# A change to a kernel

A Trainium2 kernel in Tile. Each change is traced through the code before it is run; then its result is given, and at the end why.

## The inputs

From the reference program:

~~~python
D_MODEL = 1024
BATCH = 1
SEQ = 512
DEPTH = 1
NSA_HEADS = 8
NSA_KV_HEADS = 2
NSA_GROUP = NSA_HEADS // NSA_KV_HEADS
NSA_HEAD_DIM = 128
CMP_BLOCK = 32
CMP_STRIDE = 16
CMP_HIDDEN = 256
SEL_BLOCK = 64
SEL_TOPK = 16
WINDOW = 512
NSA_Q_BLOCK = 64
MLA_HEADS = 8
MLA_Q_RANK = 384
MLA_KV_RANK = 256
MLA_NOPE_DIM = 128
MLA_ROPE_DIM = 64
MLA_QK_DIM = MLA_NOPE_DIM + MLA_ROPE_DIM
MLA_V_DIM = 128
MLA_Q_BLOCK = 128
D_FF = 2816
CONV_WIDTH = 3
ROPE_THETA = 10000.0
NORM_EPS = 1e-6
NEG_INF = -1e30
SEL_FORCE = 1e9
W_NSA_Q = NSA_HEADS * NSA_HEAD_DIM
W_NSA_KV = NSA_KV_HEADS * NSA_HEAD_DIM
IN_SPLITS = (W_NSA_Q,
             W_NSA_KV, W_NSA_KV,
             W_NSA_KV, W_NSA_KV,
             W_NSA_KV, W_NSA_KV,
             3 * NSA_HEADS,
             MLA_Q_RANK, MLA_KV_RANK,
             MLA_ROPE_DIM,
             2 * D_MODEL)
IN_WIDTH = sum(IN_SPLITS)
IN_OFFSETS = tuple(int(v) for v in np.cumsum(IN_SPLITS)[:-1])
~~~

The reference program's inputs, by name, type and shape:

~~~text
x: float32 [1, 512, 1024]
c: float32 [1, 1024]
w_ada: float32 [1, 1024, 6144]
b_ada: float32 [1, 6144]
attn_norm: float32 [1, 1024]
ffn_norm: float32 [1, 1024]
w_in: float32 [1, 1024, 5336]
nsa_q_norm: float32 [1, 128]
nsa_kc_norm: float32 [1, 128]
nsa_ks_norm: float32 [1, 128]
nsa_kw_norm: float32 [1, 128]
cmp_k_pe: float32 [1, 32, 128]
cmp_k_w1: float32 [1, 4096, 256]
cmp_k_w2: float32 [1, 256, 128]
cmp_v_pe: float32 [1, 32, 128]
cmp_v_w1: float32 [1, 4096, 256]
cmp_v_w2: float32 [1, 256, 128]
mla_cq_norm: float32 [1, 384]
mla_ckv_norm: float32 [1, 256]
w_uq: float32 [1, 384, 1536]
w_ukv: float32 [1, 256, 2048]
mla_q_norm: float32 [1, 192]
mla_k_norm: float32 [1, 192]
w_o: float32 [1, 1024, 1024]
w_up: float32 [1, 1024, 5632]
w_conv: float32 [1, 3, 5632]
b_conv: float32 [1, 5632]
w_down: float32 [1, 2816, 1024]
~~~

## The kernel

This version passes the check below. Parts that the changes do not touch are left out, as marked.

~~~python
from contextlib import ExitStack
import numpy as np
import concourse.bass as bass
import concourse.tile as tile
from concourse import mybir
from concourse._compat import with_exitstack
from concourse.masks import make_identity
F32 = mybir.dt.float32
F32R = mybir.dt.float32r
BF16 = mybir.dt.bfloat16
AF = mybir.ActivationFunctionType
ALU = mybir.AluOpType
AX = mybir.AxisListType
P = 128
S = 512
D = 1024
NT = S // P
KD = D // P
HD = 128
EPS = 1e-6
NEG = -1e30
BIG_F = 3e38
DFF = 2816
NF = DFF // P
O_Q, O_KC, O_VC, O_KS, O_VS, O_KW, O_VW = 0, 1024, 1280, 1536, 1792, 2048, 2304
O_NG, O_CQ, O_CKV, O_KR, O_BG = 2560, 2584, 2968, 3224, 3288
QK = 192
TABW = 1665
RD = 64
LATE = (0, 1, 1, 1, 2, 2, 2, 3, 3, 4, 5, 6, 7, 8, 9, 9, 9)
X_ACT = ((0, 0, 1, 1), (1, 1, 1, 1))
# ... lines 32 to 38 left out
):
    nc = tc.nc
    vec, act, pool, pe = nc.vector, nc.scalar, nc.gpsimd, nc.tensor
    dma = nc.sync.dma_start
    dma2 = nc.gpsimd.dma_start
    const = ctx.enter_context(tc.tile_pool(name="const", bufs=1))
    big = ctx.enter_context(tc.tile_pool(name="big", bufs=1))
    wp = ctx.enter_context(tc.tile_pool(name="wp", bufs=1))
    pj = ctx.enter_context(tc.tile_pool(name="pj", bufs=1))
    sm = ctx.enter_context(tc.tile_pool(name="sm", bufs=4))
    ps = ctx.enter_context(tc.tile_pool(name="ps", bufs=2, space=bass.MemoryType.PSUM))
    W_PRIO = [-50]
    def priority(offset):
        def deco(fn):
            def run(*a, **k):
                with tc.high_priority(offset=offset()):
                    return fn(*a, **k)
            return run
        return deco
    BANKS = {"S": 2, "T": 2, "O": 1, "G": 2, "F": 1}
    def bank(tag):
        return ps.tile([P, 512], F32, name="ps" + tag, tag=tag, bufs=BANKS[tag])
    BIG = {"hT": 16, "U": 8, "KV": 6, "KS": 2, "cq": 10, "q": 4, "ml": 12}
    def slot(tag, name, dtype=F32):
        n = 544 if tag == "KS" else 512
        return big.tile([P, n], dtype, name=name, tag=tag, bufs=BIG[tag])
    def f(ap):
        return ap.bitcast(F32)
    def split(hi, lo, src):
        act.activation(hi, src, AF.Copy)
        vec.tensor_sub(lo, src, f(hi))
    def mm(o, lhsT, rhs, start, stop, pin=False):
        ins = pe.matmul(o, lhsT, rhs, start=start, stop=stop, skip_group_check=True)
        if pin:
            tc.keep_in_program_order(ins)
    def mm3(o, ah, al, bh, bl, start, stop, pin=False):
        mm(o, ah, bh, start, False, pin)
        mm(o, ah, bl, False, False, pin)
        mm(o, al, bh, False, stop, pin)
    def raw_unit():
        return wp.tile([P, 512], F32, name="wr", tag="wr", bufs=5)
    @priority(lambda: W_PRIO[0])
    def load_w(segs, k0, kk, raw=None, tag=None):
        n = sum(g[2] for g in segs)
        assert kk * n <= 512
        raw = raw_unit() if raw is None else raw
        if tag:
            wh, wl = slot(tag, "wh", F32R), slot(tag, "wl", F32R)
        else:
            wh = wp.tile([P, 512], F32R, name="wh", tag="wh", bufs=4)
            wl = wp.tile([P, 512], F32R, name="wl", tag="wl", bufs=4)
        rv, hv, lv = (a[:, :kk * n].rearrange("p (k n) -> p k n", k=kk) for a in (raw, wh, wl))
        at = 0
        for src, c0, m in segs:
            dma(rv[:, :, at:at + m],
                src[k0 * P:(k0 + kk) * P, c0:c0 + m].rearrange("(k p) n -> p k n", p=P))
            at += m
        split(wh[:, :kk * n], wl[:, :kk * n], raw[:, :kk * n])
        return hv, lv
    def gemv_step(acc, w, k, init):
        if k == 0 and init:
            vec.tensor_scalar(acc, w, csil[:, 0:1], None, op0=ALU.mult)
        else:
            vec.scalar_tensor_tensor(acc, w, csil[:, k:k + 1], acc, op0=ALU.mult, op1=ALU.add)
    def gemv(acc, c0, init, ks=range(KD)):
        for k in ks:
            w = raw_unit()
            dma(w, w_ada[k * P:(k + 1) * P, c0:c0 + 512])
            gemv_step(acc, w, k, init)
    def rstd(o, ss, n, shape):
        ms = sm.tile(list(shape), F32, name="ms", tag="ms")
        vec.tensor_scalar(ms, ss, 1.0 / n, EPS, op0=ALU.mult, op1=ALU.add)
        nh = neghalf[:shape[0]]
        nh = nh.to_broadcast(list(shape)) if len(shape) == 2 else nh.unsqueeze(2).to_broadcast(list(shape))
        pool.tensor_tensor(o, ms, nh, op=ALU.pow)
    ident = const.tile([P, P], F32, name="ident")
    make_identity(nc, ident)
    neghalf = const.tile([P, 1], F32, name="neghalf")
    vec.memset(neghalf, -0.5)
    one = pj.tile([P, 512], F32, name="one", tag="t1")[:, 0:P]
    vec.memset(one, 1.0)
    onesr = const.tile([P, P], F32R, name="onesr")
    vec.tensor_copy(onesr, one)
    ones = f(onesr)
    fold = const.tile([P, 64], F32, name="fold")
# ... lines 124 to 127 left out
    colA = const.tile([P, 64], F32, name="colA")
    colB = const.tile([P, 76], F32, name="colB")
    gcol = const.tile([P, 1], F32, name="gcol")
    qcol = const.tile([P, 1], F32, name="qcol")
    csil = const.tile([P, KD], F32, name="csil")
    cw = const.tile([P, 4, 2 * NF], F32, name="cw")
    pe_t = colB[:, 12:76]
    mA = const.tile([P, KD], F32, name="mA")
    mS = const.tile([P, KD], F32, name="mS")
    fA = const.tile([P, KD], F32, name="fA")
    fS = const.tile([P, KD], F32, name="fS")
    maskr = const.tile([P, 512], BF16, name="maskr")
    tabs = const.tile([P, TABW], F32, name="tabs")
    CT, ST = tabs[:, 0:512], tabs[:, 512:1024]
    mC = tabs[:, 1024:1280].rearrange("p (t d) -> p t d", t=NT)
    mSn = tabs[:, 1280:1536].rearrange("p (t d) -> p t d", t=NT)
    maskc = tabs[:, 1536:1664].rearrange("p (t n) -> p t n", t=NT)
    rowc = tabs[:, 1664:1665]
    rowg = const.tile([P, 384], F32, name="rowg")
    g_mk, g_mq = rowg[:, 0:RD], rowg[:, RD:2 * RD]
    g_k = rowg[:, P:3 * P].rearrange("p (a d) -> p a d", a=2)
    gates = const.tile([P, 24, NT], F32, name="gates")
    krr = const.tile([P, NT, RD], F32, name="krr")
    krp = const.tile([P, NT, 2, RD], F32, name="krp")
    sskr = const.tile([P, NT], F32, name="sskr")
    kch = const.tile([P, 64], F32R, name="kch")
    kcl = const.tile([P, 64], F32R, name="kcl")
    vc3 = const.tile([96, 2, HD], F32R, name="vc3")
    hTh, hTl = [], []
    cqT, ckvT = [], []
    def gemm256(segs, post, tag="G", side=None, per=0):
        lh, ll = hTh, hTl
        bs = [bank(tag), bank(tag)]
        for u in range(4):
            wh, wl = load_w(segs, 2 * u, 2)
            for kk in range(2):
                k = 2 * u + kk
                for t in range(NT):
                    ts = slice(t * P, (t + 1) * P)
                    mm3(bs[t // 2][:, (t % 2) * 256:(t % 2 + 1) * 256], lh[k][:, ts], ll[k][:, ts],
                        wh[:, kk, :], wl[:, kk, :], t % 2 == 0 and k == 0, k == KD - 1)
            for _ in range(per):
                next(side, None)
        for th in range(2):
            post(th, bs[th])
    def rope_2x2(b, th, gain, m, name, C_t, S_t):
        qg = pj.tile([P, 512], F32, name=name, tag="qg")
        vec.tensor_mul(qg.rearrange("p (t e) -> p t e", t=m), b.rearrange("p (t e) -> p t e", t=m), gain)
        a1 = pj.tile([P, 512], F32, name="a1", tag="t1")
        a2 = pj.tile([P, 512], F32, name="a2", tag="t2")
# ... lines 178 to 181 left out
        vec.tensor_tensor(
            a2.rearrange("p (t h x d) -> p t h x d", t=2, h=2, x=2),
            bass.AP(tensor=qg.tensor, offset=qg.offset + 64,
                    ap=[qg.ap[0], [256, 2], [128, 2], [-64, 2], [1, 64]]),
            bass.AP(tensor=sv.tensor, offset=sv.offset, ap=[sv.ap[0], [HD, 2], [0, 2], [64, 2], [1, 64]]),
            op=ALU.mult)
        vec.tensor_add(a1, a1, a2)
        return a1
    def sumsq(b, dst):
        n = b.shape[-1]
        sq = pj.tile([P, QK], F32, name="sq", tag="sqs")
        act.activation(sq[:, 0:n], b, AF.Square, accum_out=dst)
    KV = {}
    def kv_group(g, s1=None, s2=None, tag="G"):
        Kt = {}
        for br in range(2):
            tg = ("KS", "KV")[br]
            Kt[br] = (slot(tg, f"Kh{br}", F32R), slot(tg, f"Kl{br}", F32R))
        if g:
            act.activation(Kt[0][0][:, 0:32], f(kch[:, 32:64]), AF.Copy)
            act.activation(Kt[0][1][:, 0:32], f(kcl[:, 32:64]), AF.Copy)
        KV[g] = (Kt, [])
        tabl = []
        def post_k(th, b):
            if not tabl:
                for src in (rope_c, rope_s):
                    tt_ = raw_unit().rearrange("p (t d) -> p t d", t=NT)
                    dma(tt_, src)
                    tabl.append(tt_)
            s4 = sm.tile([P, 4], F32, name="s4")
            for i in range(4):
                sumsq(b[:, i * HD:(i + 1) * HD], s4[:, i:i + 1])
            r4 = sm.tile([P, 4], F32, name="r4")
# ... lines 215 to 217 left out
            kn = pj.tile([P, 512], F32, name="kn", tag="qg")
            vec.tensor_mul(kn.rearrange("p (a d) -> p a d", a=4), a.rearrange("p (a d) -> p a d", a=4),
                           r4.unsqueeze(2).to_broadcast([P, 4, HD]))
            tr = bank("F")
            for br in range(2):
                for tt in range(2):
                    pe.transpose(tr[:, (br * 2 + tt) * P:(br * 2 + tt + 1) * P],
                                 kn[:, (tt * 2 + br) * P:(tt * 2 + br + 1) * P], ident)
            for br in range(2):
                cs = slice(th * 256 + 32 * (1 - br), (th + 1) * 256 + 32 * (1 - br))
                split(Kt[br][0][:, cs], Kt[br][1][:, cs], tr[:, br * 256:(br + 1) * 256])
        gemm256([(w_in, O_KS + g * P, P), (w_in, O_KW + g * P, P)], post_k, tag, s1, 4 if s1 else 0)
        V = KV[g][1]
        def post_v(th, b):
            vh, vl = slot("KV", f"Vh{th}", F32R), slot("KV", f"Vl{th}", F32R)
            split(vh, vl, b)
            V.append((vh, vl))
        gemm256([(w_in, O_VS + g * P, P), (w_in, O_VW + g * P, P)], post_v, "G", s2, 4 if s2 else 0)
    NQ = {}
    def q_head(h):
# ... lines 238 to 243 left out
        qg = pj.tile([P, 512], F32, name="qgT", tag="qg")
        act.activation(qg, b, AF.Copy, scale=qcol)
        sq = pj.tile([P, 512], F32, name="sqT", tag="t1")
# ... lines 247 to 250 left out
        rq = sm.tile([P, NT], F32, name="rq", tag="rq")
        rstd(rq, sb[:, 0:NT], HD, [P, NT])
        a2 = pj.tile([P, 512], F32, name="a2", tag="t2")
        vec.tensor_mul(a2[0:64, :], qg[64:128, :], ST[64:128, :])
        vec.tensor_mul(a2[64:128, :], qg[0:64, :], ST[0:64, :])
        a1 = pj.tile([P, 512], F32, name="a1", tag="t1")
        vec.tensor_mul(a1, qg, CT)
        vec.tensor_add(a1, a1, a2)
        qh, ql = slot("q", "qh", F32R), slot("q", "ql", F32R)
        split(qh, ql, a1)
        nrq = sm.tile([P, NT], F32, name="nrq", tag="nrq")
        vec.tensor_scalar(nrq, rq, -1.0, None, op0=ALU.mult)
        NQ[h] = (qh, ql, rq, nrq)
    MQ = {}
    def mla_q_pair(p):
# ... lines 266 to 268 left out
        ss = sm.tile([P, 2, NT], F32, name="ssm", tag="ssm")
        rq = sm.tile([P, 2, NT], F32, name="rm", tag="rm")
        sl = [load_w([(w_uq, p * 384, 384)], k, 1) for k in range(3)]
        for th in range(2):
            qn = pj.tile([P, 2, 2, HD], F32, name="qn", tag="qn")
            qr = pj.tile([P, 2, 2, RD], F32, name="qr", tag="qr")
            for tt in range(2):
# ... lines 276 to 278 left out
                for k in range(3):
                    wh, wl = sl[k]
                    mm3(b[:, 0:384], cqT[k][0][:, ts], cqT[k][1][:, ts], wh[:, 0, :], wl[:, 0, :],
                        k == 0, k == 2)
                bv = b[:, 0:384].rearrange("p (h e) -> p h e", h=2)
                for h in range(2):
                    sumsq(bv[:, h, :], ss[:, h, t:t + 1])
                act.activation(qn[:, tt], bv[:, :, 0:HD], AF.Copy)
                vec.tensor_mul(qr[:, tt], bv[:, :, HD:QK], g_mq[:, None, :].to_broadcast([P, 2, RD]))
            a12 = pj.tile([P, 512], F32, name="a12", tag="t1")
            a1, a2 = a12[:, 0:256], a12[:, 256:512]
            cv = mC[:, 2 * th:2 * th + 2, :].unsqueeze(2).to_broadcast([P, 2, 2, RD])
            vec.tensor_tensor(a1.rearrange("p (t h d) -> p t h d", t=2, h=2), qr, cv, op=ALU.mult)
            sv = mSn[:, 2 * th:2 * th + 2, :]
            vec.tensor_tensor(
                a2.rearrange("p (t h x d) -> p t h x d", t=2, h=2, x=2),
                bass.AP(tensor=qr.tensor, offset=qr.offset + 32,
                        ap=[qr.ap[0], [128, 2], [64, 2], [-32, 2], [1, 32]]),
                bass.AP(tensor=sv.tensor, offset=sv.offset, ap=[sv.ap[0], [RD, 2], [0, 2], [32, 2], [1, 32]]),
                op=ALU.mult)
            a3 = pj.tile([P, 512], F32, name="a3", tag="t2")
            vec.tensor_tensor(a3.rearrange("p (a u d) -> p a u d", a=4, u=2),
                              a1.rearrange("p (a d) -> p a d", a=4).unsqueeze(2).to_broadcast([P, 4, 2, RD]),
                              a2.rearrange("p (a d) -> p a d", a=4).unsqueeze(2).to_broadcast([P, 4, 2, RD]), op=ALU.add)
            cs = slice(th * 256, (th + 1) * 256)
            tr = bank("F")
            for h in range(2):
                for tt in range(2):
                    pe.transpose(tr[:, (h * 2 + tt) * P:(h * 2 + tt + 1) * P], qn[:, tt, h, :], ident)
            for h in range(2):
                tv = tr[:, h * 256:(h + 1) * 256]
                act.activation(qnh[h][:, cs], tv, AF.Copy, scale=gcol)
                vec.scalar_tensor_tensor(qnl[h][:, cs], tv, gcol, f(qnh[h][:, cs]), op0=ALU.mult, op1=ALU.subtract)
            tr = bank("F")
            for h in range(2):
# ... lines 314 to 316 left out
            act.activation(qst[th], tr, AF.Copy)
            vec.tensor_sub(qst[th][RD:P], tr[RD:P], f(qst[th][RD:P]))
        rstd(rq.rearrange("p h t -> p (h t)"), ss.rearrange("p h t -> p (h t)"), QK, [P, 8])
        nrq = sm.tile([P, 2, NT], F32, name="nrm", tag="nrm")
        vec.tensor_scalar(nrq, rq, -1.0, None, op0=ALU.mult)
        MQ[p] = (qnh, qnl, qst, nrq)
    MK = {}
    def mla_kv(h):
        knh, knl = slot("ml", "knh", F32R), slot("ml", "knl", F32R)
        krh, krl = slot("ml", "krh", F32R), slot("ml", "krl", F32R)
        vh, vl = slot("ml", "vh", F32R), slot("ml", "vl", F32R)
        wh, wl = load_w([(w_ukv, h * 256, 256)], 0, 2)
        kraw = pj.tile([P, NT, HD], F32, name="kraw", tag="qn")
        ss = sm.tile([P, NT], F32, name="ssk", tag="ssk")
        for th in range(2):
            b = bank("G")
            for tt in range(2):
                t = 2 * th + tt
                ts = slice(t * P, (t + 1) * P)
                for k in range(2):
                    mm3(b[:, tt * 256:(tt + 1) * 256], ckvT[k][0][:, ts], ckvT[k][1][:, ts], wh[:, k, :], wl[:, k, :],
                        tt == 0 and k == 0, k == 1)
            bv = b.rearrange("p (t e) -> p t e", t=2)
            t2 = slice(2 * th, 2 * th + 2)
            for tt in range(2):
                sumsq(bv[:, tt, 0:HD], ss[:, 2 * th + tt:2 * th + tt + 1])
            act.activation(kraw[:, t2, :], bv[:, :, 0:HD], AF.Copy)
            v2 = slice(th * 256, (th + 1) * 256)
            split(vh[:, v2].rearrange("p (t d) -> p t d", t=2), vl[:, v2].rearrange("p (t d) -> p t d", t=2),
                  bv[:, :, HD:256])
        tot = sm.tile([P, NT], F32, name="tot", tag="tot")
        vec.tensor_add(tot, ss, sskr)
        rk = sm.tile([P, NT], F32, name="rk", tag="rk")
        rstd(rk, tot, QK, [P, NT])
        vec.tensor_mul(kraw, kraw, rk.unsqueeze(2).to_broadcast([P, NT, HD]))
        vec.tensor_tensor(krp, krr.unsqueeze(2).to_broadcast([P, NT, 2, RD]),
                          rk.unsqueeze(2).unsqueeze(3).to_broadcast([P, NT, 2, RD]), op=ALU.mult)
        tr = bank("F")
        for t in range(NT):
            pe.transpose(tr[:, t * P:(t + 1) * P], kraw[:, t, :], ident)
        split(knh, knl, tr)
        tr = bank("F")
        for t in range(NT):
            pe.transpose(tr[:, t * P:(t + 1) * P], krp[:, t].rearrange("p a d -> p (a d)"), ident)
        act.activation(krh, tr, AF.Copy)
        vec.tensor_sub(krl[0:RD], tr[0:RD], f(krh[0:RD]))
        MK[h] = (knh, knl, krh, krl, vh, vl)
    with tc.tile_pool(name="p1", bufs=1) as p1:
        x8 = [p1.tile([P, 4, 512], F32, name=f"x{t}", tag="x8", bufs=2) for t in range(2)]
        xt = [[x8[t // 2][:, (t % 2) * 2 + i, :] for i in range(2)] for t in range(NT)]
        qs = [slot("q", f"qs{i}") for i in range(4)]
        rowsA = p1.tile([64, P], F32, name="rowsA")
        dma(rowsA, vec_a)
# ... lines 370 to 375 left out
        cth = sm.tile([P, KD], F32, name="cth")
# ... lines 377 to 379 left out
        ssh = sm.tile([P, NT, 2], F32, name="ssh")
        ssx = sm.tile([P, NT], F32, name="ssx")
        rsx = sm.tile([P, NT], F32, name="rsx")
        for t in range(NT):
            for i in range(2):
                if i:
                    scr = pj.tile([P, 512], F32, name="scr", tag="t2")
                    vec.tensor_tensor_reduce(scr, xt[t][i], xt[t][i], 1.0, 0.0, ALU.mult, ALU.add, ssh[:, t, i:i + 1])
                else:
                    scr = pj.tile([P, 512], F32, name="scr", tag="qg")
# ... lines 390 to 395 left out
        def x_half(i):
            for t in range(NT):
                if X_ACT[i][t]:
                    act.activation(xt[t][i], xt[t][i], AF.Copy, scale=rsx[:, t:t + 1])
                else:
                    vec.tensor_scalar(xt[t][i], xt[t][i], rsx[:, t:t + 1], None, op0=ALU.mult)
            for k in range(4 * i, 4 * i + 4):
                tr = bank("T")
                for t in range(NT):
                    pe.transpose(tr[:, t * P:(t + 1) * P], xt[t][i][:, (k % 4) * P:(k % 4 + 1) * P], ident)
                xk = slot("KV", f"xnT{k}") if k < 6 else slot("KS", f"xnT{k}")[:, 0:512]
                act.activation(xk, tr, AF.Copy)
                xnT.append(xk)
        x_half(0)
        ACC = {}
        def mod_acc(j):
            if j % 2 == 0:
                acc = slot("U", "acc")
                for k in range(KD):
                    a = slot("ml", "ada")
                    dma(a.rearrange("p (s n) -> p s n", s=2),
                        w_ada[k * P:(k + 1) * P, 0:2 * D].rearrange("p (s n) -> p s n", s=2)[:, :, j * P:(j + 2) * P])
                    gemv_step(acc, a, k, True)
                for i in range(2):
                    ACC[j + i] = [acc[:, s * 256 + i * P:s * 256 + (i + 1) * P] for s in range(2)]
        def mod_cols(j):
            b = bank("T")
            for s in range(2):
                mm(b[:, s:s + 1], ACC[j][s], ones[:, 0:1], True, True)
            vec.tensor_add(mS[:, j:j + 1], b[:, 0:1], colA[:, 16 + j:17 + j])
            bp = sm.tile([P, 1], F32, name="bp")
            vec.scalar_tensor_tensor(bp, b[:, 1:2], 1.0, colA[:, 24 + j:25 + j], op0=ALU.add, op1=ALU.add)
            vec.tensor_mul(mA[:, j:j + 1], bp, colA[:, 8 + j:9 + j])
        rowsB = p1.tile([76, P], F32, name="rowsB")
# ... lines 430 to 437 left out
        def late_load(i):
            for dst, src in late[LATE[i]:LATE[i + 1]]:
                tc.keep_in_program_order(dma(dst, src))
# ... lines 441 to 443 left out
        def prep(k):
            mod_acc(k)
            mod_cols(k)
            wk[k] = (load_w([(w_in, O_NG, 408)], k, 1, slot("cq", "wr1")),
                     load_w([(w_in, O_KC, 384)], k, 1, slot("cq", "wr2")))
            late_load(k)
            h = pj.tile([P, 512], F32, name="h", tag="t1")
            act.activation(h, xnT[k], AF.Identity, scale=mA[:, k:k + 1], bias=mS[:, k:k + 1])
            hh, hl = slot("hT", f"hTh{k}", F32R), slot("hT", f"hTl{k}", F32R)
            split(hh, hl, h)
            hTh.append(hh)
            hTl.append(hl)
# ... lines 456 to 476 left out
        gt = p1.tile([P, NT, 24], F32, name="gt")
        cqn, ckvn = [], []
        for t in range(NT):
            b = bA[t]
            act.activation(gt[:, t, :], b[:, 0:24], AF.Tanh, scale=0.5)
            s1 = sm.tile([P, 1], F32, name="s1")
            sq = pj.tile([P, 512], F32, name="sq", tag="t2")
            act.activation(sq[:, 0:384], b[:, 24:408], AF.Square, accum_out=s1)
            r1 = sm.tile([P, 1], F32, name="r1")
# ... lines 486 to 504 left out
        for g in range(2):
            b = bF[g]
            a1 = pj.tile([P, 512], F32, name="a1", tag="t1")
            a2 = pj.tile([P, 512], F32, name="a2", tag="t2")
# ... lines 509 to 519 left out
        for t in range(NT):
            b = bB[t]
            s1 = sm.tile([P, 1], F32, name="s1")
            sq = pj.tile([P, 512], F32, name="sq", tag="t2")
            act.activation(sq[:, 0:256], b[:, 0:256], AF.Square, accum_out=s1)
            act.activation(sq[:, 256:320], b[:, 256:320], AF.Square, accum_out=sskr[:, t:t + 1])
            r1 = sm.tile([P, 1], F32, name="r1")
# ... lines 527 to 554 left out
        def compress(src, off, w1, w2, done):
            H = bank("O")
            for b in range(2):
                X = p1.tile([P, 16, P], F32R, name="X", tag="x8", bufs=2)
# ... lines 559 to 571 left out
            hs = pj.tile([P, 512], F32, name="hs", tag="qn")
# ... lines 573 to 576 left out
            th = pj.tile([P, 512], F32, name="th", tag="kr")
# ... lines 578 to 586 left out
        def done_k(o):
            sq = pj.tile([P, 512], F32, name="sqc", tag="qn")
            sqv = sq[0:32, 0:256].rearrange("p (g d) -> p g d", g=2)
            act.activation(sqv, o, AF.Square)
            s2 = sm.tile([32, 2], F32, name="s2c")
            vec.reduce_sum(s2, sqv, axis=AX.X)
            r2 = sm.tile([32, 2], F32, name="r2c")
            rstd(r2, s2, HD, [32, 2])
            kn = pj.tile([P, 512], F32, name="kcn", tag="kr")
# ... lines 596 to 600 left out
            kt = pj.tile([P, 512], F32, name="kct", tag="kr")
# ... lines 602 to 605 left out
        def done_v(o):
            act.activation(vc3[0:32], o, AF.Copy)
            act.activation(vc3[32:64], o, AF.Copy)
            vec.tensor_sub(vc3[64:96], o, f(vc3[0:32]))
# ... lines 610 to 614 left out
        for _ in cv:
            pass
    def gate_acc(acc, c0, i):
        vec.memset(acc, 0.0)
        dma2(acc[0:1, :], b_ada[0:1, c0 + i * 512:c0 + (i + 1) * 512])
        gemv(acc, c0 + i * 512, False)
    def gate_out(row, acc, i):
        b = bank("F")
        ah, al = (pj.tile([P, 512], F32R, name=n, tag=g) for n, g in (("gh", "t1"), ("gl", "t2")))
        split(ah, al, acc)
        mm(b, onesr, ah, True, False)
        mm(b, onesr, al, False, True)
        act.activation(row[:, i * 512:(i + 1) * 512], b, AF.Copy, scale=0.5)
    BG, UT = {}, {}
    W_PRIO[0] = -50
    q_head(0)
    with tc.tile_pool(name="p2", bufs=1) as p2:
        def bgate(i):
            b = bank("G")
            for u in range(2):
                wh, wl = load_w([(w_in, O_BG + i * P, P)], 4 * u, 4)
                for kk in range(4):
                    k = 4 * u + kk
                    mm3(b, wh[:, kk, :], wl[:, kk, :], hTh[k], hTl[k], k == 0, k == KD - 1)
            g = p2.tile([P, 512], F32, name="bg", tag="bg", bufs=2)
            act.activation(g, b, AF.Tanh, scale=0.5)
            BG[i] = g
        @priority(lambda: 100)
        def pv(O, first, hf, PT, V):
            PTh, PTl = PT
            a = 2 * hf
            c0 = hf * 256
            for j in range(a + 2):
                vh, vl = V(j)
                if j <= a:
                    o, r = O[:, c0:c0 + 256], slice(j * 256, (j + 1) * 256)
                else:
                    o, r = O[:, c0 + P:c0 + 256], slice((a + 1) * 256, (a + 1) * 256 + P)
                mm3(o, vh, vl, PTh[:, r], PTl[:, r], first and j == 0, j == a + 1)
        def half(hf, qk, V, nrq, gate, O, first, sc=None):
            a = 2 * hf
            nt = ((a + 1) * P, (a + 2) * P)
            off = (0, nt[0])
            Pt = p2.tile([P, 896], F32, name="Pt", tag="Pt", bufs=2)
            nm = sm.tile([P, 2], F32, name="nm", tag="nm")
            Sb = []
            for x2 in range(2):
                i = a + x2
                n = nt[x2]
                b = bank("S")
                o = 32 if sc is not None and i < 3 else 0
                ko = 0 if o or sc is None else 32
                ts = slice(i * P, (i + 1) * P)
                for e, (q, k) in enumerate(qk):
                    mm(b[:, 0:o + n], q(ts), k[:, ko:ko + o + n], e == 0, e == len(qk) - 1)
                    if ko:
                        mm(b2[:, 416:448], q(ts), k[:, 0:32], False, e == len(qk) - 1)
                if sc is not None:
                    vec.tensor_add(sc[:, i, :], b2[:, 416:448] if ko else b[:, 0:32], maskc[:, i, :])
                b2, b = b, b[:, o:o + n]
                vec.tensor_tensor_reduce(b, b, maskr[:, S - n:S], nrq[:, i:i + 1], BIG_F, ALU.add, ALU.min, nm[:, x2:x2 + 1])
                Sb.append(b)
            sums = sm.tile([P, 2], F32, name="sums", tag="sums")
            for x2 in range(2):
                i = a + x2
                act.activation(Pt[:, off[x2]:off[x2] + nt[x2]], Sb[x2], AF.Exp,
                               bias=nm[:, x2:x2 + 1], scale=-1.0, accum_out=sums[:, x2:x2 + 1])
            r = sm.tile([P, 2], F32, name="r", tag="r")
            vec.reciprocal(r, sums)
            if gate is not None:
                vec.tensor_mul(r, r, gate[:, a:a + 2])
            for x2 in range(2):
                v = Pt[:, off[x2]:off[x2] + nt[x2]]
                if gate is None or x2 == 0:
                    act.activation(v, v, AF.Copy, scale=r[:, x2:x2 + 1])
                else:
                    vec.tensor_scalar(v, v, r[:, x2:x2 + 1], None, op0=ALU.mult)
            blocks = []
            for j in range(a + 2):
                for x2 in range(2):
                    if j <= a + x2:
                        blocks.append(off[x2] + j * P)
            PTh = p2.tile([P, 896], F32R, name="PTh", tag="PTh", bufs=2)
            PTl = p2.tile([P, 896], F32R, name="PTl", tag="PTl", bufs=2)
            for b0 in range(0, len(blocks), 4):
                bl = blocks[b0:b0 + 4]
                tr = bank("T")
                for e, o in enumerate(bl):
                    pe.transpose(tr[:, e * P:(e + 1) * P], Pt[:, o:o + P], ident)
                cs = slice(b0 * P, (b0 + len(bl)) * P)
                split(PTh[:, cs], PTl[:, cs], tr[:, 0:len(bl) * P])
            pv(O, first, hf, (PTh, PTl), V)
        def cmp_lane(h, sc, O, i0, i1):
            g, rq = h // 4, NQ[h][2][:, i0:i1]
            n = i1 - i0
            nm = sm.tile([P, NT], F32, name="nmc", tag="nmc")[:, 0:n]
            vec.tensor_reduce(nm, sc[:, i0:i1, :], axis=AX.X, op=ALU.max, negate=True)
            nb = sm.tile([P, NT], F32, name="nbc", tag="nbc")[:, 0:n]
            vec.tensor_mul(nb, nm, rq)
            sums = sm.tile([P, NT], F32, name="sumc", tag="sumc")[:, 0:n]
            pc = sm.tile([P, NT, 32], F32, name="pc", tag="pc", bufs=1)[:, 0:n, :]
            for i in range(n):
                act.activation(pc[:, i, :], sc[:, i0 + i, :], AF.Exp, bias=nb[:, i:i + 1], scale=rq[:, i:i + 1],
                               accum_out=sums[:, i:i + 1])
            r = sm.tile([P, NT], F32, name="rc", tag="rc")[:, 0:n]
            vec.reciprocal(r, sums)
            vec.tensor_mul(r, r, gates[:, 3 * h, i0:i1])
            p3 = sm.tile([P, NT, 3, 32], F32, name="p3", tag="p3", bufs=1)[:, 0:n]
            vec.tensor_tensor(p3, pc.unsqueeze(2).to_broadcast([P, n, 3, 32]),
                              r.unsqueeze(2).unsqueeze(3).to_broadcast([P, n, 3, 32]), op=ALU.mult)
            tr = bank("T")
            for i in range(n):
                pe.transpose(tr[0:96, i * P:(i + 1) * P], p3[:, i].rearrange("p a n -> p (a n)"), ident)
            pt = p2.tile([P, 896], F32R, name="pt", tag="PTh", bufs=2)[0:96, 0:n * P]
            act.activation(pt, tr[0:96, 0:n * P], AF.Copy)
            vec.tensor_sub(pt[32:64], tr[32:64, 0:n * P], f(pt[32:64]))
            mm(O[:, i0 * P:i1 * P], vc3[:, g, :], pt, False, True)
        def nsa_half(h, hf, O, sc):
            qh, ql, _, nrq = NQ[h]
            Kt, V = KV[h // 4]
            for br in range(2):
                kh, kl = Kt[br]
                def vf(j, br=br):
                    s = slice((j % 2) * 256 + br * P, (j % 2) * 256 + (br + 1) * P)
                    return V[j // 2][0][:, s], V[j // 2][1][:, s]
                qf = [lambda ts, q=q: q[:, ts] for q in (qh, ql)]
                half(hf, [(qf[0], kh), (qf[0], kl), (qf[1], kh)], vf, nrq, gates[:, 3 * h + 1 + br, :], O, hf == 0 and br == 0,
                     None if br else sc)
                if not br and (hf or h == 7):
                    cmp_lane(h, sc, O, 2 * hf if h == 7 else 0, 2 * hf + 2)
        def mla_half(h, hf, O):
            qnh, qnl, qst, nrq = MQ[h // 2]
            knh, knl, krh, krl, vh, vl = MK[h]
            g = h % 2
            qn = [lambda ts, q=q: q[:, ts] for q in (qnh[g], qnl[g])]
            qr = [lambda ts, r=r: qst[hf][r, g * 256 + ts.start % 256:g * 256 + ts.start % 256 + P] for r in (slice(0, P), slice(0, RD))]
            half(hf, [(qn[0], knh), (qn[0], knl), (qn[1], knh), (qr[0], krh), (qr[1], krl[0:RD])],
                 lambda j: (vh[:, j * P:(j + 1) * P], vl[:, j * P:(j + 1) * P]), nrq[:, h % 2, :], None, O, hf == 0)
        def nsa_head(h):
            O = bank("O")
            sc = sm.tile([P, NT, 32], F32, name="sc", tag="sc", bufs=1)
            nsa_half(h, 0, O, sc)
            nsa_half(h, 1, O, sc)
            return O
        def mla_head(h):
            O = bank("O")
            mla_half(h, 0, O)
            mla_half(h, 1, O)
            return O
        def gemv_cols(acc, c0, dst, plus1):
            bcols = bank("F")
            for i in range(4):
                mm(bcols[:, i:i + 1], acc[:, i * P:(i + 1) * P], ones[:, 0:1], True, True)
            bc = colA[:, 16 + c0 // P:20 + c0 // P]
            if plus1:
                vec.scalar_tensor_tensor(dst, bcols[:, 0:4], 1.0, bc, op0=ALU.add, op1=ALU.add)
            else:
                vec.tensor_add(dst, bcols[:, 0:4], bc)
        def comb_a(h, Oa, cs=slice(0, S)):
            if h not in UT:
                UT[h] = slot("U", f"u{h}")
            vec.scalar_tensor_tensor(UT[h][:, cs], BG[h][:, cs], 1.0, Oa[:, cs], op0=ALU.add, op1=ALU.mult)
        def comb_b(h, Ob, cs=slice(0, S)):
            t2 = pj.tile([P, 512], F32, name="c2", tag="kr")[:, cs]
            vec.scalar_tensor_tensor(t2, BG[8 + h][:, cs], 1.0, Ob[:, cs], op0=ALU.add, op1=ALU.mult)
            vec.tensor_add(UT[h][:, cs], UT[h][:, cs], t2)
        ga = const.tile([P, D], F32, name="ga", tag="grow")
        for h in range(7):
# ... lines 783 to 785 left out
                mla_q_pair(h // 2)
            bgate(h)
            if h == 3:
                kv_group(1)
            q_head(h + 1)
            comb_a(h, Oa)
            bgate(8 + h)
            comb_b(h, mla_head(h))
            if h < 6:
                acc = p2.tile([P, 512], F32, name="acc2", tag="acc2")
                if h < 4:
                    c0, dst = ((3 * D, fS), (4 * D, fA))[h // 2]
                    c0 += (h % 2) * 512
                    gemv(acc, c0, True)
                    gemv_cols(acc, c0, dst[:, 4 * (h % 2):4 * (h % 2) + 4], h >= 2)
                else:
                    gate_acc(acc, 2 * D, h - 4)
                    gate_out(ga, acc, h - 4)
        vec.tensor_mul(fA, fA, colB[:, 0:8])
        Oa, Ob = bank("O"), bank("F")
        mla_kv(7)
        sc = sm.tile([P, NT, 32], F32, name="sc", tag="sc", bufs=1)
        bgate(7)
        bgate(15)
        for hf in range(2):
            cs = slice(hf * 256, (hf + 1) * 256)
            nsa_half(7, hf, Oa, sc)
            comb_a(7, Oa, cs)
            mla_half(7, hf, Ob)
            comb_b(7, Ob, cs)
    with tc.tile_pool(name="p3", bufs=1) as p3:
        uh, ul = [], []
        for h in range(8):
            tg = "cq" if h < 5 else "KV"
            a, b = slot(tg, f"uh{h}", F32R), slot(tg, f"ul{h}", F32R)
            for cs in ((slice(0, 256), slice(256, 512)) if h == 7 else (slice(0, 512),)):
                split(a[:, cs], b[:, cs], UT[h][:, cs])
            uh.append(a)
            ul.append(b)
        x2 = [[slot("U", f"x2_{t}{i}") for i in range(2)] for t in range(NT)]
        for t in range(NT):
            for i in range(2):
                dma2(x2[t][i], x[t * P:(t + 1) * P, i * 512:(i + 1) * 512])
        h2h = [slot("hT", f"h2h{k}", F32R) for k in range(KD)]
        h2l = [slot("hT", f"h2l{k}", F32R) for k in range(KD)]
        def norm2(th):
            xn = []
            for tt in range(2):
                t = 2 * th + tt
                hv = [p3.tile([P, 512], F32, name="xn", tag="xn", bufs=4) for _ in range(2)]
                s2 = sm.tile([P, 2], F32, name="s2")
                for i in range(2):
                    act.activation(hv[i], x2[t][i], AF.Square, accum_out=s2[:, i:i + 1])
                s1 = sm.tile([P, 1], F32, name="s1")
                vec.tensor_add(s1, s2[:, 0:1], s2[:, 1:2])
                r1 = sm.tile([P, 1], F32, name="r1")
                rstd(r1, s1, D, [P, 1])
                for i in range(2):
                    vec.tensor_scalar(hv[i], x2[t][i], r1, None, op0=ALU.mult)
                xn.append(hv)
            cs = slice(th * 256, (th + 1) * 256)
            for k2 in range(4):
                tr = bank("T")
# ... lines 849 to 852 left out
                hf = pj.tile([P, 512], F32, name="hf", tag="t2")
                for kk in range(2):
                    k = 2 * k2 + kk
                    hs = slice(kk * 256, (kk + 1) * 256)
                    vec.tensor_scalar(hf[:, hs], tr[:, hs], fA[:, k:k + 1], fS[:, k:k + 1], op0=ALU.mult, op1=ALU.add)
                    split(h2h[k][:, cs], h2l[k][:, cs], hf[:, hs])
        for th in range(2):
            for nb in range(4):
                cs = slice(nb * 256, (nb + 1) * 256)
                b = bank("G")
                for u in range(4):
                    wh, wl = load_w([(w_o, nb * 256, 256)], 2 * u, 2)
                    for kk in range(2):
                        k = 2 * u + kk
                        for tt in range(2):
                            t = 2 * th + tt
                            ts = slice(t * P, (t + 1) * P)
                            mm3(b[:, tt * 256:(tt + 1) * 256], uh[k][:, ts], ul[k][:, ts], wh[:, kk, :],
                                wl[:, kk, :], tt == 0 and k == 0, k == KD - 1)
                y = pj.tile([P, 512], F32, name="y", tag="t1")
# ... lines 873 to 880 left out
        gf = const.tile([P, D], F32, name="gf", tag="grow")
        FF = {}
        def ff_load(i, tag=None):
            FF[i] = [(bank(("OF" if i == 2 else "GS")[hv]), [load_w([(w_up, (hv * NF + i) * P, P)], 4 * u, 4, None, tag) for u in range(2)])
                     for hv in range(2)]
        def ff_mm(i, hs=slice(0, S)):
            for b, ws in FF[i]:
                for k in range(KD):
                    wh, wl = ws[k // 4]
                    mm3(b[:, hs], wh[:, k % 4, :], wl[:, k % 4, :], h2h[k][:, hs], h2l[k][:, hs],
                        k == 0 and hs.start == 0, k == KD - 1)
# ... lines 892 to 896 left out
        for i in range(NF):
# ... lines 898 to 902 left out
            for half_, (b, ws) in enumerate(ff):
                j = half_ * NF + i
                v = p3.tile([P, 512], F32, name="cv", tag="xn", bufs=4)
# ... lines 906 to 911 left out
            th = pj.tile([P, 512], F32, name="sg", tag="t1")
# ... lines 913 to 915 left out
            if 2 * i < len(tags):
                ah, al = (p3.tile([P, 512], F32R, name=n, tag="a8", bufs=8) if tags[2 * i] == "a8" else
                          slot(tags[2 * i], n, F32R)[:, 0:512] for n in ("ah", "al"))
            else:
                ah = pj.tile([P, 512], F32R, name="axh", tag="qg")
                al = pj.tile([P, 512], F32R, name="axl", tag="kr")
            split(ah, al, th)
            aT.append((ah, al))
            if i in (4, 10):
                acc = p3.tile([P, 512], F32, name="acc3", tag="acc3")
# ... lines 926 to 928 left out
        for nh in range(2):
# ... lines 930 to 938 left out
            for t in range(NT):
                y = pj.tile([P, 512], F32, name="yo", tag=("t1", "t2")[t % 2])
# ... lines 941 to 945 left out
def _shape_constants():
    pos = np.arange(S, dtype=np.float32)
    def cs(dim):
        half = dim // 2
        inv = (10000.0 ** (-np.arange(half, dtype=np.float64) * 2.0 / dim)).astype(np.float32)
        ang = (pos[:, None] * inv[None, :]).astype(np.float64)
        return np.cos(ang).astype(np.float32), np.sin(ang).astype(np.float32)
    def tok(a):
        return np.ascontiguousarray(a.reshape(NT, P, -1).transpose(1, 0, 2))
# ... lines 955 to 974 left out
_ORDER = ['x', 'w_ada', 'b_ada', 'w_in', 'cmp_k_w1', 'cmp_v_w1', 'w_uq', 'w_ukv', 'w_o', 'w_up', 'w_down',
# ... lines 976 to 978 left out
    def rows(*names):
        return np.concatenate([g[n].reshape(-1, P) for n in names], 0)
# ... lines 981 to 995 left out
def kernel(**inputs):
# ... lines 997 to 999 left out
    arrays, args = {}, []
    for name, a in _arrays(inputs).items():
        arrays[f"in_{name}_dram"] = a
        args.append(nc.dram_tensor(f"in_{name}_dram", a.shape, mybir.dt.from_np(a.dtype), kind="ExternalInput").ap())
    args.append(nc.dram_tensor("out_0_dram", (S, D), F32, kind="ExternalOutput").ap())
# ... lines 1005 to 1009 left out
~~~

## The check

Each version is built for the chip and then run in the instruction-level simulator with its race detector on. The run must end, and the outputs must be finite and agree with the reference within bounds. A version can fail by a data race, a semaphore race, a deadlock, NaN or inf, wrong values, a read of memory that it has not written, or a refusal by the build. The simulator fills memory that was never written with NaN and refuses most reads of bytes that still belong to an earlier tile. Tile gives a tile its slot at its first write; tiles of one tag take their slots in the order in which the code first writes them, while other ready work may be reordered; a deadlock over slots is found when the kernel is built. The race detector takes semaphore waits and drains, with what follows from them, as order. Queue order serves between TensorE's matmuls and transposes, except in the row-tile case below; on another engine it does not order a compute instruction's write after an earlier compute instruction's read, whatever the distance. It also counts as data races, when nothing orders them, two engines on one PSUM bank and 32-partition quadrant, reads included; two matmuls from different row tiles of one tiling mode into one bank and quadrant; and two Pool instructions in which different Q7 cores both read or both write the same 16 partitions, the cores being counted from each operand's start partition. A wait on an engine's compute instruction covers its earlier compute instructions. Most reads of SBUF or PSUM bytes last written under another tensor's name are refused, padding included.

## Change 1, to the kernel above

~~~diff
--- before.py
+++ after.py
@@ -76,7 +76,7 @@
         mm(o, ah, bl, False, False, pin)
         mm(o, al, bh, False, stop, pin)
     def raw_unit():
-        return wp.tile([P, 512], F32, name="wr", tag="wr", bufs=5)
+        return wp.tile([P, 512], F32, name="wr", tag="wr", bufs=4)
     @priority(lambda: W_PRIO[0])
     def load_w(segs, k0, kk, raw=None, tag=None):
         n = sum(g[2] for g in segs)
@@ -148,7 +148,6 @@
     g_k = rowg[:, P:3 * P].rearrange("p (a d) -> p a d", a=2)
     gates = const.tile([P, 24, NT], F32, name="gates")
     krr = const.tile([P, NT, RD], F32, name="krr")
-    krp = const.tile([P, NT, 2, RD], F32, name="krp")
     sskr = const.tile([P, NT], F32, name="sskr")
     kch = const.tile([P, 64], F32R, name="kch")
     kcl = const.tile([P, 64], F32R, name="kcl")
@@ -349,6 +348,7 @@
         rk = sm.tile([P, NT], F32, name="rk", tag="rk")
         rstd(rk, tot, QK, [P, NT])
         vec.tensor_mul(kraw, kraw, rk.unsqueeze(2).to_broadcast([P, NT, HD]))
+        krp = pj.tile([P, 512], F32, name="krp", tag="kr").rearrange("p (t a d) -> p t a d", t=NT, a=2)
         vec.tensor_tensor(krp, krr.unsqueeze(2).to_broadcast([P, NT, 2, RD]),
                           rk.unsqueeze(2).unsqueeze(3).to_broadcast([P, NT, 2, RD]), op=ALU.mult)
         tr = bank("F")
@@ -651,7 +651,19 @@
                 else:
                     o, r = O[:, c0 + P:c0 + 256], slice((a + 1) * 256, (a + 1) * 256 + P)
                 mm3(o, vh, vl, PTh[:, r], PTl[:, r], first and j == 0, j == a + 1)
-        def half(hf, qk, V, nrq, gate, O, first, sc=None):
+        HEAD_BLOCKS = (((0, 0), (0, 1), (1, 1)), ((1, 2), (1, 3), (0, 2), (0, 3), (2, 2), (2, 3), (3, 3)))
+        HEAD_AT = {1: (256, 384), 2: (896, 256), 3: (1152, 128)}
+        @priority(lambda: 100)
+        def pv_head(O, first, PT, V):
+            for j in range(NT):
+                vh, vl = V(j)
+                if j == 0:
+                    ph, pl = (bass.AP(tensor=t.tensor, offset=t.offset, ap=[t.ap[0], [640, 2], [1, 256]]) for t in PT)
+                else:
+                    at, n = HEAD_AT[j]
+                    ph, pl = (t[:, at:at + n] for t in PT)
+                mm3(O[:, j * P:S], vh, vl, ph, pl, first and j == 0, j == NT - 1)
+        def half(hf, qk, V, nrq, gate, O, first, sc=None, PT=None):
             a = 2 * hf
             nt = ((a + 1) * P, (a + 2) * P)
             off = (0, nt[0])
@@ -689,20 +701,25 @@
                     act.activation(v, v, AF.Copy, scale=r[:, x2:x2 + 1])
                 else:
                     vec.tensor_scalar(v, v, r[:, x2:x2 + 1], None, op0=ALU.mult)
-            blocks = []
-            for j in range(a + 2):
-                for x2 in range(2):
-                    if j <= a + x2:
-                        blocks.append(off[x2] + j * P)
-            PTh = p2.tile([P, 896], F32R, name="PTh", tag="PTh", bufs=2)
-            PTl = p2.tile([P, 896], F32R, name="PTl", tag="PTl", bufs=2)
+            if PT is None:
+                order = [(j, a + x2) for j in range(a + 2) for x2 in range(2) if j <= a + x2]
+                PTh = p2.tile([P, 1280], F32R, name="PTh", tag="PTh", bufs=2)
+                PTl = p2.tile([P, 1280], F32R, name="PTl", tag="PTl", bufs=2)
+                to = 0
+            else:
+                order = HEAD_BLOCKS[hf]
+                PTh, PTl = PT
+                to = hf * 384
+            blocks = [off[i - a] + j * P for j, i in order]
             for b0 in range(0, len(blocks), 4):
                 bl = blocks[b0:b0 + 4]
                 tr = bank("T")
                 for e, o in enumerate(bl):
                     pe.transpose(tr[:, e * P:(e + 1) * P], Pt[:, o:o + P], ident)
-                cs = slice(b0 * P, (b0 + len(bl)) * P)
+                cs = slice(to + b0 * P, to + (b0 + len(bl)) * P)
                 split(PTh[:, cs], PTl[:, cs], tr[:, 0:len(bl) * P])
+            if PT is not None:
+                return
             pv(O, first, hf, (PTh, PTl), V)
         def cmp_lane(h, sc, O, i0, i1):
             g, rq = h // 4, NQ[h][2][:, i0:i1]
@@ -725,41 +742,55 @@
             tr = bank("T")
             for i in range(n):
                 pe.transpose(tr[0:96, i * P:(i + 1) * P], p3[:, i].rearrange("p a n -> p (a n)"), ident)
-            pt = p2.tile([P, 896], F32R, name="pt", tag="PTh", bufs=2)[0:96, 0:n * P]
+            pt = p2.tile([P, 1280], F32R, name="pt", tag="PTh", bufs=2)[0:96, 0:n * P]
             act.activation(pt, tr[0:96, 0:n * P], AF.Copy)
             vec.tensor_sub(pt[32:64], tr[32:64, 0:n * P], f(pt[32:64]))
             mm(O[:, i0 * P:i1 * P], vc3[:, g, :], pt, False, True)
-        def nsa_half(h, hf, O, sc):
+        def pair_of_pt():
+            return [p2.tile([P, 1280], F32R, name=n, tag=n, bufs=2) for n in ("PTh", "PTl")]
+        def nsa_args(h, br):
             qh, ql, _, nrq = NQ[h]
             Kt, V = KV[h // 4]
+            kh, kl = Kt[br]
+            def vf(j):
+                s = slice((j % 2) * 256 + br * P, (j % 2) * 256 + (br + 1) * P)
+                return V[j // 2][0][:, s], V[j // 2][1][:, s]
+            qf = [lambda ts, q=q: q[:, ts] for q in (qh, ql)]
+            return [(qf[0], kh), (qf[0], kl), (qf[1], kh)], vf, nrq, gates[:, 3 * h + 1 + br, :]
+        def nsa_half(h, hf, O, sc):
             for br in range(2):
-                kh, kl = Kt[br]
-                def vf(j, br=br):
-                    s = slice((j % 2) * 256 + br * P, (j % 2) * 256 + (br + 1) * P)
-                    return V[j // 2][0][:, s], V[j // 2][1][:, s]
-                qf = [lambda ts, q=q: q[:, ts] for q in (qh, ql)]
-                half(hf, [(qf[0], kh), (qf[0], kl), (qf[1], kh)], vf, nrq, gates[:, 3 * h + 1 + br, :], O, hf == 0 and br == 0,
-                     None if br else sc)
-                if not br and (hf or h == 7):
-                    cmp_lane(h, sc, O, 2 * hf if h == 7 else 0, 2 * hf + 2)
-        def mla_half(h, hf, O):
+                half(hf, *nsa_args(h, br), O, hf == 0 and br == 0, None if br else sc)
+                if not br:
+                    cmp_lane(h, sc, O, 2 * hf, 2 * hf + 2)
+        def mla_args(h, hf):
             qnh, qnl, qst, nrq = MQ[h // 2]
             knh, knl, krh, krl, vh, vl = MK[h]
             g = h % 2
             qn = [lambda ts, q=q: q[:, ts] for q in (qnh[g], qnl[g])]
             qr = [lambda ts, r=r: qst[hf][r, g * 256 + ts.start % 256:g * 256 + ts.start % 256 + P] for r in (slice(0, P), slice(0, RD))]
-            half(hf, [(qn[0], knh), (qn[0], knl), (qn[1], knh), (qr[0], krh), (qr[1], krl[0:RD])],
-                 lambda j: (vh[:, j * P:(j + 1) * P], vl[:, j * P:(j + 1) * P]), nrq[:, h % 2, :], None, O, hf == 0)
+            return ([(qn[0], knh), (qn[0], knl), (qn[1], knh), (qr[0], krh), (qr[1], krl[0:RD])],
+                    lambda j: (vh[:, j * P:(j + 1) * P], vl[:, j * P:(j + 1) * P]), nrq[:, h % 2, :], None)
+        def mla_half(h, hf, O):
+            half(hf, *mla_args(h, hf), O, hf == 0)
         def nsa_head(h):
             O = bank("O")
             sc = sm.tile([P, NT, 32], F32, name="sc", tag="sc", bufs=1)
-            nsa_half(h, 0, O, sc)
-            nsa_half(h, 1, O, sc)
+            for br in range(2):
+                args = nsa_args(h, br)
+                PT = pair_of_pt()
+                for hf in range(2):
+                    half(hf, *args, O, False, None if br else sc, PT)
+                pv_head(O, br == 0, PT, args[1])
+                if not br:
+                    cmp_lane(h, sc, O, 0, NT)
             return O
         def mla_head(h):
             O = bank("O")
-            mla_half(h, 0, O)
-            mla_half(h, 1, O)
+            PT = pair_of_pt()
+            for hf in range(2):
+                args = mla_args(h, hf)
+                half(hf, *args, O, False, None, PT)
+            pv_head(O, True, PT, args[1])
             return O
         def gemv_cols(acc, c0, dst, plus1):
             bcols = bank("F")
@@ -792,7 +823,7 @@
             bgate(8 + h)
             comb_b(h, mla_head(h))
             if h < 6:
-                acc = p2.tile([P, 512], F32, name="acc2", tag="acc2")
+                acc = slot("U", "acc2")
                 if h < 4:
                     c0, dst = ((3 * D, fS), (4 * D, fA))[h // 2]
                     c0 += (h % 2) * 512
~~~

### Trace

**Step 1. The diff in order.**
- `raw_unit`: tag `wr` in `wp` goes from 5 to 4 slots of 2048 B.
- `krp` leaves `const` (4·2·64·4 = 2048 B) and becomes, inside `mla_kv`, a view of a `[P, 512]` tile in `pj`, tag `kr`, one slot.
- New `HEAD_BLOCKS`, `HEAD_AT` and `pv_head`: O gets one matmul group over 512, 384, 256 and 128 columns. `half` gains `PT`.
- `half`: block order comes from (j, i) pairs. `PTh`/`PTl` widen from 896 to 1280 columns. With `PT` given, it writes at `to = hf * 384` and returns before `pv`.
- `cmp_lane`: `pt` is allocated at 1280 columns. `nsa_half` always calls `cmp_lane` for its own half.
- `nsa_args`, `mla_args`, `pair_of_pt`; `nsa_head` and `mla_head` go branch by branch with one PT pair for both halves.
- `acc2` moves from `p2` to `slot("U", ...)`, 8 slots.

**Step 2. Space.** While `p2` is open: `wr` −2048, `krp` −2048, `acc2` −2048. PT tags grow by 2 tags × 2 slots × 384 × 4 = 6144. The net is 0 bytes. While `p1` or `p3` is open the total falls by 4096. `kr` already holds `[P, 512]` F32 tiles (`c2`), so it does not grow. Space is settled.

**Step 3. Four raw slots.** Can one step of code need five raw tiles at once? `load_w` fills a raw tile and `split` reads it immediately; nothing later reads it. `gemv` takes one per k and consumes it in `gemv_step`. The longest holder is `post_k`, where two tiles in `tabl` live through `post_k(0)` and `post_k(1)`. All four `load_w` calls of that `gemm256` precede `post`, so their raws free independently. The next ones, for V, can fill the two remaining slots, and `post_k(1)` depends on none of them. The demand is two held plus one moving, which is under four. `compress` and parts of `kv_group` are left out, so what they hold cannot be read; no printed line needs five.

**Step 4. `krp` in tag `kr`.** The shape is 512 = 4·2·64, and the output and both broadcast inputs are `[P, 4, 2, 64]`. All 512 columns are written by the `vec.tensor_tensor` before `pe.transpose(... krp[:, t].rearrange("p a d -> p (a d)"))` reads them, and `krp[:, t]` has strides 64 and 1, so it merges to 128 columns. In `kr`, the printed neighbours are `c2` in `comb_b` (written, then read by the following add) and the compress tiles. Could `krp` wait on something that waits on it? Its slot frees after four transposes into bank `F`. Those wait for the previous `F` tile, read by `split(knh, knl, tr)`, which needs nothing from `kr`. A prior `c2` needs only `BG`, an O bank that is already computed, and `UT`. No loop forms. For h = 7, `Ob = bank("F")` is requested before `mla_kv(7)` but first written in `mla_half(7, 0)`, so `mla_kv`'s F tiles come first.

**Step 5. Source blocks by hand.** For hf = 0: a = 0, nt = (128, 256), off = (0, 128). Pairs (0,0), (0,1), (1,1) give 0, 128, 256, all inside the 384 written columns. For hf = 1: a = 2, nt = (384, 512), off = (0, 384). Pair (1,2) gives 128; (1,3) gives 512; (0,2) gives 0; (0,3) gives 384; (2,2) gives 256; (2,3) gives 640; (3,3) gives 768. That is seven distinct blocks ending at 896, and no causal block is missing.

**Step 6. Destination blocks.** hf = 0: one pass, `cs` = 0:384. hf = 1: `to` = 384; b0 = 0 gives 384:896 (four blocks, a full 512-column bank), b0 = 4 gives 896:1280 (three blocks). Layout: (0,0)@0, (0,1)@128, (1,1)@256, (1,2)@384, (1,3)@512, (0,2)@640, (0,3)@768, (2,2)@896, (2,3)@1024, (3,3)@1152. All 1280 columns are written under this tile before `pv_head` is called.

**Step 7. `pv_head` reads.** j = 0: `[[640, 2], [1, 256]]` reads 0..255 and 640..895, which are i = 0, 1, 2, 3 for block 0, against `O[:, 0:512]`. j = 1: 256..639 is (1,1), (1,2), (1,3) against `O[:, 128:512]`, 384 columns. j = 2: 896..1151 against `O[:, 256:512]`. j = 3: 1152..1279 against `O[:, 384:512]`. Every size agrees. Is the j = 0 operand legal? Its partition dimension is `t.ap[0]`, and the later steps stay in the row, with the last at 895 < 1280. The output is 512 fp32 columns, one bank, as the Trainium skill's PSUM page requires. The rhs is 3-D with 512 elements against a 2-D output of 512; the Trainium skill does not say that ranks must match, and a refusal by the builder would be an unseen rule. The tile's `.tensor` carries F32R, and `rope_2x2` builds an AP from a tile in the same way, though with F32. A small doubt stays over both.

**Step 8. Accumulation bits.** For `nsa_head`, br = 0: `first` is true, so the first matmul has start and overwrites all 512 columns; the rest accumulate. `cmp_lane(h, sc, O, 0, NT)` adds with start False over columns 0:512, whose bits are set. br = 1: `first` False, everything adds. `half` is passed `first` = False but returns before using it. `mla_head` passes True. The skill's PSUM page says start clears the bank's bits over the written quadrants; here only one start occurs per O tile, and it is first. The writes overlap in O, so they stay ordered.

**Step 9. Head 7.** `nsa_half` passes `hf == 0 and br == 0`. The first matmul there covers `O[:, 0:256]`; it clears the bank's bits, and hf = 1 then overwrites columns 256:512 where bits are clear. `cmp_lane` with 2·hf..2·hf+2 equals the old h == 7 arguments. Other heads no longer call `nsa_half`. With `PT` None, the comprehension yields the old order and `to` = 0, as `pv` reads it (j·256, last at 768:896).

**Step 10. Arguments.** `nsa_args` returns four items: qk, vf, nrq, gate. `mla_args` returns four, the last None. The call then fills O, first, sc, PT correctly. `qst[hf]` differs by half and `mla_args` is recomputed per hf; `args[1]`, the V lambda, is the same in both. `vf` takes `br` from the parameter of `nsa_args`.

**Step 11. PT slots.** Order in tag `PTh` for a head: PTh(br 0), `pt`, PTh(br 1), PTh(mla). Two slots. `pt` needs one while PTh(br 0) may still be read; PTh(br 1) waits for `pv_head(br 0)`, whose operands are complete. `PTl` has two slots too, without `pt` among its tiles. `pt`'s used area `[0:96, 0:512]` is fully written by the activation. `sc` has its four i rows filled by both br-0 halves before `cmp_lane` reads them.

**Step 12. `acc2` in U.** Could eight slots run out? UT[0..7] live until the splits in `p3`. Order: UT0, acc0, UT1, ..., UT5, acc5, UT6, UT7. At acc5, seven are held; UT6 makes eight; UT7 waits for acc5, whose readers in `gate_out` do not depend on head 7. A strict ring would send UT4 into UT0's slot, but allocation is from a free pool. The earlier `acc` tiles of `p1` end in `mod_cols`. Each new acc is written whole: by `tensor_scalar` at k = 0, or by `memset` before the row DMA.

**Step 13. Weighing.** No printed line gives a fault. The riskiest new access is the split read at j = 0, closed by `HEAD_BLOCKS`, which puts (0,2), (0,3) at exactly 640. Residual risk lies in the builder's view of that operand and in hidden holders of `wr`. The forecast is that the version passes.

Verdict before the run: it passes the check (chance of passing: 86 in 100).

### Result

The version passed the check. It also gave the right result on a Trainium2 chip.

## Why change 1 passed

A near version was refused by the build:

~~~text
ValueError: Not enough space for pool "p2" with 33 kb per partition, max_allocated=0 in MemoryType.SB. There was 27.15625 kb per partition left
  Pool allocated at kernel.py:631
  line 1037, in kernel: tile_hybrid_layer(tc, *args)
~~~

From that version to this one:

~~~diff
--- before.py
+++ after.py
@@ -77,5 +77,5 @@
         mm(o, al, bh, False, stop, pin)
     def raw_unit():
-        return wp.tile([P, 512], F32, name="wr", tag="wr", bufs=5)
+        return wp.tile([P, 512], F32, name="wr", tag="wr", bufs=4)
     @priority(lambda: W_PRIO[0])
     def load_w(segs, k0, kk, raw=None, tag=None):
@@ -149,5 +149,4 @@
     gates = const.tile([P, 24, NT], F32, name="gates")
     krr = const.tile([P, NT, RD], F32, name="krr")
-    krp = const.tile([P, NT, 2, RD], F32, name="krp")
     sskr = const.tile([P, NT], F32, name="sskr")
     kch = const.tile([P, 64], F32R, name="kch")
@@ -350,4 +349,5 @@
         rstd(rk, tot, QK, [P, NT])
         vec.tensor_mul(kraw, kraw, rk.unsqueeze(2).to_broadcast([P, NT, HD]))
+        krp = pj.tile([P, 512], F32, name="krp", tag="kr").rearrange("p (t a d) -> p t a d", t=NT, a=2)
         vec.tensor_tensor(krp, krr.unsqueeze(2).to_broadcast([P, NT, 2, RD]),
                           rk.unsqueeze(2).unsqueeze(3).to_broadcast([P, NT, 2, RD]), op=ALU.mult)
@@ -824,5 +824,5 @@
             comb_b(h, mla_head(h))
             if h < 6:
-                acc = p2.tile([P, 512], F32, name="acc2", tag="acc2")
+                acc = slot("U", "acc2")
                 if h < 4:
                     c0, dst = ((3 * D, fS), (4 * D, fA))[h // 2]
~~~

The easiest break was space. The message's 33 kb for `p2` recounts as `bg` 4, `Pt` 7, `PTh` 10, `PTl` 10 and `acc2` 2. The wider PT tiles, 896 to 1280 columns, cost 2 tags × 2 slots × 384 × 4 = 6144 bytes. Only 27.15625 kb was left, 5.84375 kb too little.

Three lines answer it. `bufs=4` for `wr` frees 2 kb, and removing `krp` from `const` frees 2 kb, so 31.15625 kb should be left. `acc = slot("U", "acc2")` takes 2 kb out of `p2`, which then needs 31 kb. The margin is 160 bytes. The rule is the builder's, from the message: a pool must fit in what the open pools leave.

The reuse adds no bytes elsewhere. `kr` already holds `[P, 512]` F32 tiles such as `c2`, and `U` already has 8 slots. At `acc5`, `U` holds UT0 to UT5 and the accumulator; UT7 waits only for that accumulator, which head 7 does not feed.

The data path holds because `HEAD_BLOCKS` puts (0,2) and (0,3) at column 640, where the `[640, 2]` step reads them, and because one start per O tile comes first.

The trace in hindsight. The forecast was right. Step 2 decided it: −2048 three times against +6144 gives net 0, so `p2` fits wherever the earlier kernel fitted, and the near version's message confirms the size. The result settles Step 7's doubt over the hand-built F32R operand of three dimensions, and Step 3's over holders of `wr` in the left-out parts, for which that step rested on unseen lines. Step 12 leaned on slots coming from a free pool rather than a ring; the build went through.

To carry over. When tiles are widened in a pool that is opened late, add the growth in bytes against every slot freed in the pools open with it, and check that each tile moved into a shared tag neither enlarges that tag nor waits on a tile that needs it.
